# A change to a kernel

A Trainium2 kernel in raw Bass. Each change is traced through the code before it is run; then its result is given, and at the end why.

## The inputs

From the reference program:

~~~python
D_MODEL = 1024
BATCH = 1
SEQ = 512
DEPTH = 2
DEC_BATCH = 8
DEC_SEQ = 1
PAST_LEN = 256
PAGE_SIZE = 128
N_SUB = 3
POOL_WINDOWS = (2, 4, 8, 16)
POOL_GROUPS = 4
POOL_GROUP_DIM = D_MODEL // 16
POOL_WIDTH = POOL_GROUPS * POOL_GROUP_DIM
POOL_STATE = max(POOL_WINDOWS) - 1
HGRN_HEADS = 4
HGRN_K = 128
HGRN_V = D_MODEL // 16
HGRN_F_WIDTH = HGRN_HEADS * HGRN_K
HGRN_I_WIDTH = HGRN_HEADS * HGRN_V
HGRN_CHUNK = 64
F_FLOOR = 1e-30
N_HEADS = 8
N_KV_HEADS = 2
HEAD_DIM = 64
GROUP = N_HEADS // N_KV_HEADS
ATTN_WIDTH = N_HEADS * HEAD_DIM
KV_WIDTH = N_KV_HEADS * HEAD_DIM
IDX_HEADS = 4
IDX_DIM = 64
TOPK_MAX = 256
Q_BLOCK = 128
ROPE_THETA = 10000.0
ATTN_SCALE = HEAD_DIM ** -0.5
IDX_SCALE = (IDX_DIM * IDX_HEADS) ** -0.5
NEG_BIG = -1e30
N_BRANCH = 3
D_FF = 2816
EPS = 1e-6
IN_WIDTH = sum(IN_SPLITS)
kernel_name = 'hybrid_pool_hgrn2_dsa_macaron_step'
~~~

The reference program's inputs, by name, type and shape:

~~~text
x_prompt: float32 [1, 512, 1024]
x_sample: float32 [8, 1, 1024]
c_prompt: float32 [1, 1024]
c_sample: float32 [8, 1024]
cache_k: float32 [2, 20, 128, 2, 64]
cache_v: float32 [2, 20, 128, 2, 64]
cache_ki: float32 [2, 20, 128, 64]
page_table: int32 [8, 2]
state_pool: float32 [2, 8, 15, 256]
state_hgrn: float32 [2, 8, 4, 128, 64]
ada_w: float32 [2, 1024, 9216]
ada_b: float32 [2, 9216]
norm_g: float32 [2, 3, 1024]
ffn_wg: float32 [2, 2, 1024, 2816]
ffn_wu: float32 [2, 2, 1024, 2816]
ffn_wd: float32 [2, 2, 2816, 1024]
w_in: float32 [2, 1024, 5956]
pool_w: float32 [2, 4, 64, 64]
pool_scale: float32 [2, 256]
hgrn_lb: float32 [2, 512]
hgrn_onorm: float32 [2, 64]
q_norm: float32 [2, 64]
k_norm: float32 [2, 64]
w_ba: float32 [2, 256, 1024]
w_bb: float32 [2, 256, 1024]
w_bc: float32 [2, 512, 1024]
w_out: float32 [2, 1024, 1024]
~~~

## The kernel

This version passes the check below. Parts that the changes do not touch are left out, as marked.

~~~python
import numpy as np
import concourse.bass as bass
from concourse import mybir
from contextlib import ExitStack
F32 = mybir.dt.float32
F32R = mybir.dt.float32r
U32 = mybir.dt.uint32
I32 = mybir.dt.int32
ACT = mybir.ActivationFunctionType
ALU = mybir.AluOpType
AX = mybir.AxisListType
P = 128
DEPTH = 2
D_MODEL = 1024
KT = D_MODEL // P
SEQ = 512
NB = 8
COLS = SEQ + NB
HALF = COLS // 2
TT = SEQ // P
# ... lines 21 to 23 left out
N_SUB = 3
# ... lines 25 to 27 left out
HH, HK, HV = 4, 128, 64
HIW = HH * HV
NH, NKV, HD = 8, 2, 64
IDXH = 4
PAST = 256
PAGES = 2
LVIS = PAST + 1
TOP_PROMPT = 128
# ... lines 36 to 38 left out
IDX_SCALE = (HD * IDXH) ** -0.5
NEG_BIG = -1e30
TAKEN = -3e38
# ... lines 42 to 44 left out
SPLIT_PIECE = 512
SLOT = 2048
ROT = 15
CC = 1 + NB
# ... lines 49 to 51 left out
    for _h, _n in enumerate(UP):
# ... lines 53 to 58 left out
for _name, _n, _ in SEGMENTS:
# ... lines 60 to 64 left out
ADA_CHUNKS = 4
ADA_N = 384
ADA_SLOTS = 2 * KT
ADA_PARTS = 3
ADA_COLS = 256
ADA_Q = ADA_COLS // P
ADA_PIECES = (((0, 0, 640), (1, 0, 384)), ((0, 640, 512), (1, 384, 512)), ((0, 1152, 384), (1, 896, 640)))
# ... lines 72 to 78 stand in the diff
STREAM0, LOADS0, STREAM_SLOTS, PIECES, _at, _loads = {}, {}, {}, {}, 0, 0
for _name, _n, _pieces in STREAM:
    assert _n % 2 == 0
# ... lines 82 to 86 left out
for _name, _, _ in STREAM:
    COLUMNS.setdefault(_name, USED.get(_name, SLOT))
MIX = ("u", "hi", "H0", "aq0", "H1", "iq", "H2", "aq1", "H3", "kv", "thin", "hg")
BESIDE = ("aq0", "iq", "aq1", "kv")
# ... lines 91 to 100 left out
                                         ("merge", 9), ("merge", 10))]
# ... lines 102 to 113 stand in the diff
        if first <= i < first + per * STREAM_SLOTS[stage]:
            return (stage,) + divmod(i - first, per)
def values_at(s):
    return (s - 3) // 2 if s >= 3 and s % 2 == 1 else None
# ... lines 118 to 123 left out
for _s in range(STEPS + 2):
# ... lines 125 to 130 left out
for _name, _n in [("up00", 4 * UP[0]), ("down00", 2 * KT), ("up01", 4 * UP[1]), ("down01", 2 * KT),
                  ("mix", MIX_UNITS), ("ga0", 16), ("q0", 16), ("att", len(ATT_UNIT)), ("pc", 16),
                  ("out", 16),
                  ("up10", 4 * UP[0]), ("down10", 2 * KT), ("up11", 4 * UP[1]), ("down11", 2 * KT)]:
# ... lines 135 to 147 left out
ADA_GAPS = {1: range(53, 64), 2: range(64, 74), 3: range(88, 99), 4: range(125, 136), 5: range(136, 144)}
ADA_GAP_TURNS = {8: (0, "up10"), 11: (1, "up00"), 17: (1, "up10")}
ADA_RING = 9
ADA_STEP, ADA_TURN, ADA_LOAD = {}, {}, {}
for _n, _l, _stage, _s0, _s1 in ADA_HOSTS:
    for _slot in range(_s0, _s1):
        _i = _n + _slot - _s0
# ... lines 155 to 164 left out
    for _i, _place in enumerate(_places):
# ... lines 166 to 171 left out
    for sub in (2, 5):
# ... lines 173 to 179 left out
    pieces, at = [], 0
# ... lines 181 to 204 left out
def side_order():
    keys = []
    for l in range(DEPTH):
# ... lines 208 to 214 left out
        for hd in range(HH):
            keys.append((l, "level", hd, LEVELS[0]))
            if hd > 0:
                keys.append((l, "o", hd - 1))
            keys += [(l, "level", hd, lv) for lv in LEVELS[1:]]
# ... lines 220 to 226 stand in the diff
        keys += [(l, "s_probT",), (l, "s_o",), (l, "s_oT",)]
        keys += [(l, "norm", 2, n) for n in (0, 1)] + [(l, "ada", (9, 17)[l])]
    return keys
SIDE = {key: n for n, key in enumerate(side_order())}
# ... lines 231 to 276 left out
def build(nc, d):
    ctx = ExitStack()
    with ctx:
# ... lines 280 to 289 left out
        h_hi = sb("h_hi", [P, KT, SEQ + P], F32R)
        h_lo_at = cursor[0]
        h_lo = sb("h_lo", [P, KT, SEQ + P], F32R)
        raw = [sb(f"raw{j}", [P, SLOT]) for j in range(2)]
        w_hi = [sb(f"w_hi{j}", [P, SLOT], F32R) for j in range(2)]
# ... lines 295 to 297 left out
        ada_select = sb("ada_select", [P, ADA_CHUNKS, CC])
        ada_b = sb("ada_b", [P, DEPTH * N_SUB, 24])
        norm_g = sb("norm_g", [P, DEPTH * N_SUB, KT])
        cond = sb("cond", [P, KT, CC])
        ident = sb("ident", [P, P])
        ones = sb("ones", [P, P])
        lb = sb("lb", [P, DEPTH, HH])
        lb_rest = sb("lb_rest", [P, DEPTH, HH])
        lb_tmp = sb("lb_tmp", [P, 4, HH])
        onorm = sb("onorm", [P, DEPTH, HV])
        pool_scale = sb("pool_scale", [P, DEPTH, 2])
        col_select = sb("col_select", [P, 2 * NB - 1])
        spread_idx = sb("spread_idx", [NB, NB, IDXH])
        spread_heads = sb("spread_heads", [NB, NB * NH])
        gather_heads = sb("gather_heads", [NB * NH, NB])
        page_ids = sb("page_ids", [1, NB * PAGES], I32)
        x_tmp = sb("x_tmp", [P, NB])
        sqrt_warm = sb("sqrt_warm", [P, 1])
        eps = sb("eps", [P, 1])
        base = cursor[0]
        def area(name, shape, at, dt=F32):
            return sb(name, shape, dt, base + at)
        mid_hi = area("mid_hi", [P, UP[0], COLS], 0, F32R)
# ... lines 321 to 327 stand in the diff
        sq = area("sq", [P, COLS], 54400)
        sq_sum = area("sq_sum", [P, COLS], 56480)
        scaled = area("scaled", [P, KT, SEQ], 16640)
# ... lines 331 to 338 left out
        rot_ms = area("rot_ms", [P, 4, TT + 1, ROT], 15040)
# ... lines 340 to 347 left out
        rotT = area("rotT", [P, 8, COLS], 16640)
        vals = area("vals", [P, TT + 1, NKV * HD], 33280)
        wi = area("wi", [P, TT + 1, IDXH], 35840)
        rotT_s = area("rotT_s", [P, 8, NB], 35936)
# ... lines 352 to 378 left out
        o_ms = area("o_ms", [P, 4, TT + 1, HH], 93824)
# ... lines 380 to 382 left out
        score = area("score", [P, SEQ], 67808)
        work = area("work", [P, SEQ], 69856)
        mask = [area(f"mask{j}", [P, SEQ], 71904 + 2048 * j) for j in range(2)]
# ... lines 386 to 391 stand in the diff
        row_sum = area("row_sum", [P, NH], 97088)
        row_inv = area("row_inv", [P, NH], 97120)
        k_page = area("k_page", [P, NB, PAGES, P], 16640)
        v_page = area("v_page", [P, NB, PAGES, P], 24832)
# ... lines 396 to 403 stand in the diff
        work_s = area("work_s", [NB, LVIS], 89440)
# ... lines 405 to 417 left out
        part = area("part", [P, 2, HALF], 94880)
# ... lines 419 to 428 left out
        const_loaded = sem("const_loaded")
# ... lines 430 to 432 left out
        w_loaded = [sem(f"w_loaded{j}") for j in range(2)]
        head_split = [sem(f"head_split{j}") for j in range(2)]
# ... lines 435 to 443 left out
        side_full = sem("side_full")
# ... lines 445 to 452 left out
        root_ready = sem("root_ready")
        ms_ready = sem("ms_ready")
        scaled_ready = sem("scaled_ready")
        h_hi_ready = sem("h_hi_ready")
        h_lo_ready = sem("h_lo_ready")
# ... lines 458 to 480 left out
        rel_ready = sem("rel_ready")
        index_taken = sem("index_taken")
        logits_full = sem("logits_full")
# ... lines 484 to 488 left out
        causal_loaded = sem("causal_loaded")
# ... lines 490 to 517 left out
        def wait_side(eng, *key):
            n, b, _ = side_unit(*key)
            eng.wait_ge(side_full, n + 1)
            return bank[4 + b], side_taken[b]
        def wait_side_taken(eng, *key):
            n, b, use = side_unit(*key)
            eng.wait_ge(side_taken[b], use + 1)
# ... lines 525 to 528 left out
        def slot_loads(l, stage, r=0):
            return 16 * (LAYER_LOADS * l + LOADS0[stage] + PIECES[stage] * (r + 1))
# ... lines 531 to 539 left out
            def link(self, ins):
                ins.then_inc(self.sem, 1)
                self.n += 1
                self.eng.wait_ge(self.sem, self.n + self.extra)
# ... lines 544 to 571 left out
        def turn_outs(s):
            nk = (s // 4 + 1) * P
            if 2 * nk <= SEQ:
                return [bank[6][:, i * nk:(i + 1) * nk] for i in range(2)]
            return [bank[6 + i][:, 0:nk] for i in range(2)]
        def values_cols(k):
# ... lines 578 to 584 stand in the diff
        def rotate(chain_, step, xs, tmp, table):
            v = nc.vector
            hw, rows = HD // 2, xs.shape[2]
# ... lines 588 to 599 left out
        def _(sp):
            sp.dma_start(cond[:], d["cond"]).then_inc(cond_loaded, 16)
            def load_ada(n):
                kind, i = ada_buffer(n)
                sub, part, k = n // KT // ADA_PARTS, n // KT % ADA_PARTS, n % KT
                if ada_previous(n) is not None:
                    sp.wait_ge(ada_used, ada_previous(n) + 1)
                for half_, first, at, count in ada_pieces(n):
                    if kind == "gap" and i < 4:
                        dst = ada_low[:, 2 * i + at // SEQ, at % SEQ:at % SEQ + count]
                    else:
                        tile = ada_ring[i] if kind == "ring" else ada_first[i] if kind == "first" else ada_gap[i - 4]
# ... lines 612 to 632 stand in the diff
                sp.wait_ge(w_split[j], use + PRIMED)
                n = COLUMNS[stage]
                sp.dma_start(raw[j][:, 0:n],
                             d["w"][bass.ds(l * LAYER_SLOTS + SLOT0[stage] + 2 * r + j, 1), :, 0:n]
                             .rearrange("o p n -> p (o n)")).then_inc(w_loaded[j], 16)
# ... lines 638 to 648 left out
            def load_yab(l, stage, slot):
                j, first = slot % 2, 2 * (stage == "q1")
                sp.wait_ge(w_split[j], slot_use(l, stage, slot // 2) + PRIMED)
                sp.dma_start(raw[j][:, 0:KT * P].rearrange("p (t n) -> p t n", t=2),
                             d["w"][l * LAYER_SLOTS + BRANCH_SOURCE[first + slot]]
                             .rearrange("p (t n) -> p t n", t=2)[:, :, 0:KT * P // 2]).then_inc(w_loaded[j], 16)
            def load_yc(l, slot):
                j = slot % 2
                sp.wait_ge(w_split[j], slot_use(l, "pc", slot // 2) + PRIMED)
                for i in range(2):
# ... lines 659 to 668 stand in the diff
            def load_pages(l, dst, src, loaded):
                for n, page in enumerate(pages):
                    sp.dma_start(dst[:, n // PAGES, n % PAGES, :],
# ... lines 672 to 685 left out
            for l in range(DEPTH):
# ... lines 687 to 701 left out
# ... lines 702 to 708 stand in the diff
# ... lines 709 to 713 left out
                sp.wait_ge(mrg_lo_ready, 2 * KT * (l + 1))
# ... lines 715 to 774 left out
        def _(act):
# ... lines 776 to 781 stand in the diff
            act.wait_ge(lb_exp, 1)
            s.activation(lb_tmp[:, 0:2, :], lb_tmp[:, 0:2, :], ACT.Exp).then_inc(lb_exp, 1)
            def head(l, stage, r, j, filled):
                act.wait_ge(w_loaded[j], slot_loads(l, stage, r))
                if filled is not None:
                    act.wait_ge(main_full, filled)
                n = COLUMNS[stage]
                s.copy(w_hi[j][:, 0:n], raw[j][:, 0:n]).then_inc(head_split[j], 1)
# ... lines 790 to 836 left out
            def norm(sub):
                l, j3 = divmod(sub, N_SUB)
                md = mod[sub % N_SUB]
                if sub == 0:
                    last_square(0)
                for n, cols in ((0, slice(0, SEQ)), (1, slice(SEQ, COLS))):
                    src, _ = wait_side(act, l, "norm", j3, n)
# ... lines 844 to 859 stand in the diff
                    act.wait_ge(h_lo_ready, 9 * (sub + 1))
# ... lines 861 to 867 stand in the diff
                                 (windows_own[:], d["windows_own"])):
                    load_sp(dst, src).then_inc(pool_loaded, 16)
                load_sp(gamma[:], d["gamma"][l, 0:ROT:NH].partition_broadcast(P)).then_inc(rope_loaded, 16)
                load_sp(rope[:], d["rope"]).then_inc(rope_loaded, 16)
                load_sp(levels[:], d["levels"][:, 0:MASKED]).then_inc(levels_loaded, 16)
# ... lines 873 to 996 left out
            def gate_group(l, stage, slot, group):
                unit = main_unit(l, stage, 4 * slot + group)
                a, hf = divmod(group, 2)
                branch, n = (2, 2 * slot + a) if stage == "gc" else (a, slot + 4 * (stage == "ga1"))
                wait_main(act, unit)
                s.activation(gate_tile(branch, n)[:, half(hf)], bank[unit % 4][:, 0:HALF], ACT.Tanh, scale=0.5)\
                 .then_inc(main_taken[unit % 4], 1)
                if group == 3:
                    head_after(l, stage, slot)
            def turned(l, t):
                n = P if t < TT else NB
                for part_ in range(2):
                    src, done = wait_side(act, l, "rotT", t, part_)
                    s.copy(rotT[:, 4 * part_:4 * part_ + 4, t * P:t * P + n],
                           src[:, 0:4 * n].rearrange("p (g n) -> p g n", g=4)).then_inc(done, 1)
            def first_gates(l):
                act.wait_ge(rot_reduced, 4 * l + 3)
                wait_side_taken(act, l, "level", HH - 1, LEVELS[MASKED - 1])
# ... lines 1015 to 1023 stand in the diff
                act.dma_start(d["hgrn_s"][l], state_s[:].rearrange("p b h v -> p (b h v)")).then_inc(hgrn_s_stored, 16)
                for group in range(3):
                    gate_group(l, "ga0", 1, group)
                turned(l, 0)
                act.dma_start(d["k_out"][l], rot[:, :, 8:10, :].rearrange("p t h n -> p t (h n)")).then_inc(kv_stored, 16)
# ... lines 1029 to 1041 stand in the diff
                        s.copy(yab_hi[:, 2 + c, 0:SEQ], src[:, :]).then_inc(y_hi_ready, 1)
# ... lines 1043 to 1055 stand in the diff
                stage, slot, place = fill_place(i)
                if stage[0] == "q":
                    if place == 1:
                        head_after(l, stage, slot)
                    return
                if stage == "ga1" and place == 0:
                    for hf_ in range(2):
                        wait_unit_taken(act, partial_unit(l, slot, hf_))
                if stage == "gc" and place in (0, 2) and slot < 2:
                    for hf_ in range(2):
# ... lines 1066 to 1072 stand in the diff
                    s.activation(src, src, ACT.Relu, scale=IDX_SCALE).then_inc(rel_ready, 1)
            def exponents(l, step):
                t, p = divmod(step, 4)
                nk = (t + 1) * P
# ... lines 1077 to 1179 left out
        def _(dve):
# ... lines 1181 to 1200 left out
            def ada_rows(part):
                dve.wait_ge(ada_used, KT * (part + 1))
                v.tensor_copy(ada_row[:], ada_sums(part)).then_inc(ada_row_ready, 1)
# ... lines 1204 to 1228 left out
            def norm(sub):
                l, j3 = divmod(sub, N_SUB)
                md = mod[sub % N_SUB]
# ... lines 1232 to 1236 left out
                if sub > 0:
                    statistics(sub)
# ... lines 1239 to 1249 stand in the diff
                scale_tile(0)
                v.tensor_tensor(h_s[:], h_s[:], bc(rstd_s[:, 0:NB].unsqueeze(1), [P, KT, NB]), ALU.mult)\
                 .then_inc(done_s, 1)
                wait_side_taken(dve, l, "norm", j3, 1)
                v.tensor_tensor(h_s[:], h_s[:], md[:, 0:8, 1:CC], ALU.add).then_inc(scaled_ready, 1)
# ... lines 1255 to 1258 left out
                dve.wait_ge(h_hi_ready, 9 * sub + 2)
                v.tensor_tensor(h_lo[:, :, SEQ:COLS], h_s[:], h_hi[:, :, SEQ:COLS].bitcast(F32),
                                ALU.subtract).then_inc(h_lo_ready, 1)
                for k in range(2, KT):
                    scale_tile(k)
# ... lines 1264 to 1269 stand in the diff
                parts = []
                for n, cols in ((0, slice(0, SEQ)), (1, slice(SEQ, COLS))):
                    src, _ = wait_side(dve, l, "norm", j3, n)
                    dve.wait_ge(root_ready, roots + n + 1)
# ... lines 1274 to 1356 left out
            def rotary_step(l, name, step):
                if step == 0:
                    for u in range(3):
                        wait_unit_taken(dve, mix_unit(l, name, u))
                    if name != "iq":
                        square_sums(l, name, 1 if name == "aq0" else 2, rot_sq[:])
                else:
                    rotate(steps, step - 1, rot[:, :, rows_of[name], :], rot_tmp[:], rope if name == "iq" else rope_q)
# ... lines 1365 to 1398 left out
            def hgrn(l):
# ... lines 1400 to 1448 left out
                def finish(hd):
                    src, done = wait_side(dve, l, "delta", hd)
                    dl = src[:, 0:TT * HV].rearrange("p (c n) -> p c n", c=TT)
                    link(v.tensor_copy(chain[:, 0], dl[:, 0]))
                    for c in range(1, TT):
                        last = v.scalar_tensor_tensor(out=chain[:, c], in0=chain[:, c - 1], scalar=decay[:, hd % 2, c:c + 1],
                                                      in1=dl[:, c], op0=ALU.mult, op1=ALU.add)
                        if c < TT - 1:
                            link(last)
                    last.then_inc(done, 1)
                    wait_side_taken(dve, l, "delta", hd)
                    v.tensor_copy(state_p[:, hd], chain[:, TT - 1]).then_inc(chain_ready, 1)
                for hd in range(HH):
# ... lines 1462 to 1466 left out
                    for n in range(len(LEVELS) - 1):
# ... lines 1468 to 1478 stand in the diff
# ... lines 1479 to 1503 left out
                dve.wait_ge(root_ready, 8 * l + 6)
                newton_rsqrt(steps, o_ms[:, 0], o_ms[:, 1], o_ms[:, 2], o_ms[:, 3])
                ov = h_o[:].rearrange("p t h v -> p (t h) v")
                link(v.tensor_tensor(ov, ov, bc(o_ms[:, 3].rearrange("p t h -> p (t h)").unsqueeze(2),
                                               [P, (TT + 1) * HH, HV]), ALU.mult))
# ... lines 1509 to 1514 stand in the diff
                    if c < 2:
                        v.tensor_tensor(yab_lo[:, 2 + c, 0:SEQ], src[:, :], yab_hi[:, 2 + c, 0:SEQ].bitcast(F32),
                                        ALU.subtract).then_inc(done, 1)
# ... lines 1518 to 1552 stand in the diff
                dve.wait_ge(logits_full, STEPS * l + step + 1)
                if step >= 2:
                    dve.wait_ge(turn_full, TURNS[STEPS] * l + TURNS[step - 1])
# ... lines 1556 to 1560 left out
            def values_tail(l, k):
                unit = main_unit(l, "values", k)
                tiles, cols = values_cols(k)
                dve.wait_ge(y_hi_ready, Y_HEADS * l + 7 + k + 1)
                v.tensor_tensor(yc_lo[:, tiles, cols], bank[unit % 4][:, 0:2 * P].rearrange("p (c n) -> p c n", c=2),
# ... lines 1566 to 1589 stand in the diff
                    return
                n = 4 * (stage == "q1") + 2 * slot + place
                for hf in range(2):
# ... lines 1593 to 1606 left out
# ... lines 1607 to 1613 stand in the diff
                for n in range(NKV):
                    ps = slice(n * HD, (n + 1) * HD)
# ... lines 1616 to 1624 stand in the diff
# ... lines 1625 to 1664 left out
            def merge(l):
# ... lines 1666 to 1673 left out
                for i in range(2 * KT):
# ... lines 1675 to 1685 left out
                    if i > 0:
# ... lines 1687 to 1697 stand in the diff
                    sub = N_SUB * l + 2 * f
                    norm(sub)
# ... lines 1700 to 1719 left out
        def _(pe):
            mm = nc.tensor.matmul
            order = [0]
            def open_side(*key):
                n, b, use = side_unit(*key)
                assert n == order[0], (key, n, order[0])
                order[0] += 1
                if use > 0:
                    pe.wait_ge(side_taken[b], use)
                return bank[4 + b]
# ... lines 1730 to 2037 left out
            def gate_group(l, stage, slot, group):
                wait_slot(l, stage, slot // 2, slot % 2)
                unit = main_unit(l, stage, 4 * slot + group)
                take_unit(unit)
                a, hf = divmod(group, 2)
                product(bank[unit % 4][:, 0:HALF], [(a * KT + k, k) for k in range(KT)], weights(slot % 2),
                        moving(h_hi, h_lo, hf)).then_inc(main_full, 1)
# ... lines 2045 to 2053 left out
            def fill(l, i):
                stage, slot, place = fill_place(i)
                if stage[0] == "q":
                    yab_tile(l, stage, slot, place)
                else:
                    gate_group(l, stage, slot, place)
# ... lines 2060 to 2065 left out
            def first_gates(l):
# ... lines 2067 to 2079 left out
                last.then_inc(side_full, 1)
# ... lines 2081 to 2083 left out
                gate_group(l, "ga0", 1, 3)
# ... lines 2085 to 2092 stand in the diff
                    for t in range(TT):
                        src = h_o[:, t].rearrange("p h v -> p (h v)")
                        last = nc.tensor.transpose(out[:, t * P:(t + 1) * P], src[:, c * P:(c + 1) * P], ident[:])
                    last.then_inc(side_full, 1)
                out = open_side(l, "ybT", 2)
                for c in range(2):
# ... lines 2099 to 2112 stand in the diff
                if pairs:
# ... lines 2114 to 2120 stand in the diff
                              start=True, stop=True)
                last.then_inc(index_full, 1)
            def logits(l, step):
                t, p = divmod(step, 4)
                nk = (t + 1) * P
# ... lines 2126 to 2313 left out
        p, n, k, _ = w.shape
# ... lines 2315 to 2317 left out
        at = LAYER_SLOTS * l
# ... lines 2319 to 2416 left out
~~~

## The check

Each version is built for the chip and then run in the instruction-level simulator with its race detector on. The run must end, and the outputs must be finite and agree with the reference within bounds. A version can fail by a data race, a semaphore race, a deadlock, NaN or inf, wrong values, a read of memory that it has not written, or a refusal by the build. The simulator fills memory that was never written with NaN and refuses most reads of bytes that still belong to an earlier tile.

## Change 1, to the kernel above

~~~diff
--- before.py
+++ after.py
@@ -72,7 +72,7 @@
 ADA_RUNS = (((0, 0, 3), (3, 6, 2), (5, 3, 3)), ((0, 8, 1), (1, 12, 3), (4, 9, 3), (7, 15, 1)),
             ((0, 18, 3), (3, 16, 2), (5, 21, 3)))
 ADA_FIRST = 2 * KT
-ADA_STAT = 12
+ADA_STAT = 10
 STREAM = [("up00", 12, 1), ("down00", 8, 1), ("up01", 10, 1), ("down01", 8, 1),
           ("mix", 12, 1), ("ga0", 4, 2), ("q0", 2, 1), ("ga1", 4, 2), ("q1", 2, 1), ("gc", 4, 2), ("pc", 2, 2),
           ("out", 4, 1), ("up10", 12, 1), ("down10", 8, 1), ("up11", 10, 1), ("down11", 8, 1)]
@@ -102,12 +102,20 @@
 BRANCH_SOURCE = [SLOT0["merge"] + n for n in (2, 3, 7, 11)]
 STEPS = 4 * TT
 STEP_FILLS, _at = [], 4
-for _n in (1, 1, 1, 2, 2, 1, 2, 1, 1, 2, 1, 2, 1, 1, 1, 1, 2, 1):
+for _n in (1, 1, 1, 2, 1, 2, 1, 1, 2, 1, 2, 1, 1, 1, 2, 1, 1, 1):
     STEP_FILLS.append(range(_at, _at + _n))
     _at += _n
-SAMPLE_FILLS = ((28,), (29,), (30, 31), (32,), (33,), (34, 35), (36,), (37,), (38, 39))
-INDEX_AT = {0: (2, 0), 2: (2, 1), 4: (3, 0), 6: (3, 1)}
-INDEX_PAIRS = 2 * (TT - 1)
+SAMPLE_FILLS = ((27, 28), (29,), (30, 31), (32,), (33,), (34, 35), (36,), (37,), (38, 39))
+INDEX_AT = {4: (3, 0), 6: (3, 1)}
+INDEX_PAIRS = 2 * (TT - 2)
+EARLY_ROUNDS = 8
+ROUNDS_AT, MASK_AT = {}, {1: 1, 6: 2, 11: 3}
+for _t, _from, _steps in ((1, EARLY_ROUNDS, ((0, 4), (1, 4))), (2, 0, ((2, 3), (3, 3), (4, 3), (5, 3), (6, 4))),
+                          (3, 0, ((7, 3), (8, 3), (9, 3), (10, 3), (11, 4)))):
+    for _s, _n in _steps:
+        ROUNDS_AT[_s] = [(_t, _from + _i) for _i in range(_n)]
+        _from += _n
+    assert _from == TOP_PROMPT // 8
 TURNS = [min(s, 2 * 4) + 2 * max(0, s - 2 * 4) for s in range(STEPS + 1)]
 def fill_place(i):
     for stage, first, per in (("q0", 0, 2), ("ga1", 4, 4), ("q1", 20, 2), ("gc", 24, 4)):
@@ -220,7 +228,10 @@
             keys += [(l, "kbT", hd), (l, "delta", hd)]
         keys.append((l, "o", HH - 1))
         keys += [(l, "i_bcast", j) for j in range(4)] + [(l, "o_sample",)]
-        keys += [(l, "rotT", t, part) for t in range(TT + 1) for part in (0, 1)]
+        for t in range(TT + 1):
+            keys += [(l, "rotT", t, part) for part in (0, 1)]
+            if t >= TT - 1:
+                keys += [(l, "early", 2 * (t - TT + 1) + i) for i in range(2)]
         keys += [(l, "ybT", c) for c in (0, 1, 2)]
         keys += [(l, "kiT_page", j) for j in range(2)] + [(l, "s_index",), (l, "s_wsel",), (l, "s_score",)]
         keys += [(l, "kT_page", j) for j in range(4)] + [(l, "s_logits",)]
@@ -321,7 +332,8 @@
         mid_lo = area("mid_lo", [P, UP[0], COLS], 24960, F32R)
         silu_g = area("silu_g", [P, 2, HALF], 49920)
         ada_ring = [area(f"ada_ring{j}", [P, ADA_CHUNKS, ADA_COLS], 58560 + 4096 * j) for j in range(ADA_RING)]
-        ada_first = [area(f"ada_first{j}", [P, ADA_CHUNKS, ADA_COLS], 4096 * j) for j in range(ADA_FIRST - ADA_RING)]
+        ada_first = [area(f"ada_first{j}", [P, ADA_CHUNKS, ADA_COLS], at)
+                     for j, at in enumerate([4096 * n for n in range(4)] + [43392, 47488, 35104])]
         ada_gap = [area(f"ada_gap{j}", [P, ADA_CHUNKS, ADA_COLS], at)
                    for j, at in enumerate([4096 * n for n in range(4)] + [43392, 47488])]
         ada_low = sb("ada_low", [P, KT, SEQ + P], at=h_lo_at)
@@ -386,6 +398,8 @@
         probs = [area(f"probs{j}", [P, SEQ], at) for j, at in enumerate((76000, 78048, 61152, 92544))]
         probT = [area(f"probT{j}", [P, 2, TT, P], 84192 + 4096 * j) for j in range(2)]
         diag = [area(f"diag{j}", [P, P], 80096 + 512 * j) for j in range(4)]
+        score1 = area("score1", [P, 2 * P], 63712)
+        work1 = area("work1", [P, 2 * P], 64736)
         causal = area("causal", [P, SEQ], 82144)
         top8 = area("top8", [P, 8], 97024)
         row_min = area("row_min", [P, NH], 97056)
@@ -396,8 +410,8 @@
         ki_page = area("ki_page", [P, NB, PAGES, HD], 63712)
         kT_s = area("kT_s", [P, NB, LVIS], 67808)
         kiT_s = area("kiT_s", [HD, NB, LVIS], 76032)
-        q_blk = area("q_blk", [P, NB, NB, NKV, 4], 84256)
-        qi_blk = area("qi_blk", [HD, NB, NB, IDXH], 86304)
+        q_blk = area("q_blk", [P, NB, NB, NKV, 4], 8320)
+        qi_blk = area("qi_blk", [HD, NB, NB, IDXH], 10368)
         prob_s = area("prob_s", [NB * NH, LVIS], 87328)
         rel_s = area("rel_s", [NB * IDXH, LVIS], 87328)
         score_s = area("score_s", [NB, LVIS], 88384)
@@ -578,7 +592,6 @@
             return slice(k % 2, 4, 2), slice(k // 2 * P, (k // 2 + 1) * P)
         def newton_rsqrt(chain_, mean, rt, tmp, out):
             v = nc.vector
-            chain_.link(v.reciprocal(rt, rt))
             chain_.link(v.tensor_tensor(tmp, rt, rt, ALU.mult))
             chain_.link(v.scalar_tensor_tensor(out=tmp, in0=tmp, scalar=-0.5, in1=mean, op0=ALU.mult, op1=ALU.mult))
             chain_.link(v.scalar_tensor_tensor(out=out, in0=tmp, scalar=1.5, in1=rt, op0=ALU.add, op1=ALU.mult))
@@ -612,21 +625,9 @@
                         dst = tile[:].rearrange("p a n -> p (a n)")[:, at:at + count]
                     sp.dma_start(dst, d["ada"][sub * ADA_SLOTS + half_ * KT + k, :, first:first + count])\
                       .then_inc(ada_loaded[ada_semaphore(n)], 16)
-            for n in range(2):
-                load_ada(n)
-            for name, tile in (("ada_b", ada_b), ("norm_g", norm_g), ("ident", ident), ("hgrn_lb", lb),
-                               ("pool_scale", pool_scale), ("col_select", col_select),
-                               ("spread_idx", spread_idx), ("spread_heads", spread_heads),
-                               ("gather_heads", gather_heads), ("page_table", page_ids),
-                               ("ada_select", ada_select)):
-                src = d[name]
-                if name == "spread_idx":
-                    src = src.rearrange("b (c h) -> b c h", h=IDXH)
-                sp.dma_start(tile[:], src).then_inc(const_loaded, 16)
-            sp.dma_start(onorm[:], d["hgrn_onorm"].partition_broadcast(P)).then_inc(const_loaded, 16)
             for k in range(2):
                 sp.dma_start(x[:, 4 * k:4 * k + 4, :], d["x"][:, 4 * k:4 * k + 4, :]).then_inc(x_loaded, 16)
-            for n in range(2, 12):
+            for n in range(10):
                 load_ada(n)
             def load_w(l, stage, r, j):
                 use = slot_use(l, stage, r)
@@ -659,10 +660,10 @@
                     sp.dma_start(raw[j][:, i * KT * P:(i + 1) * KT * P].rearrange("p (t n) -> p t n", t=2),
                                  d["w"][l * LAYER_SLOTS + BRANCH_SOURCE[2 * slot + i]]
                                  .rearrange("p (t n) -> p t n", t=2)[:, :, KT * P // 2:]).then_inc(w_loaded[j], 16)
-            for j in range(2):
-                load_w(0, "up00", 0, j)
-                for n in range(12 + 2 * j, 14 + 2 * j):
-                    load_ada(n)
+            load_w(0, "up00", 0, 0)
+            for n in range(10, ADA_FIRST):
+                load_ada(n)
+            load_w(0, "up00", 0, 1)
             sp.wait_ge(const_loaded, 16 * 12)
             pages = [sp.value_load(page_ids[0:1, n:n + 1], min_val=0, max_val=d["cache_k"].shape[1] - 1)
                      for n in range(NB * PAGES)]
@@ -702,7 +703,7 @@
                 for slot in range(4):
                     load_gates(l, "gc", slot, ((2, 2 * slot), (2, 2 * slot + 1)))
                     if slot == 0:
-                        sp.wait_ge(side_full, SIDE[(l, "ybT", 2)] + 1)
+                        sp.wait_ge(logits_full, STEPS * l + 4)
                         load_pages(l, ki_page, d["cache_ki"], ki_loaded)
                 sp.wait_ge(rotT_copied, l + 1)
                 sp.wait_ge(logits_full, STEPS * (l + 1))
@@ -776,6 +777,15 @@
             steps = Chain(act, scalar_step)
             s = nc.scalar
             load_sp = act.dma_start
+            for name, tile in (("hgrn_lb", lb), ("ada_select", ada_select), ("ada_b", ada_b), ("norm_g", norm_g),
+                               ("ident", ident), ("pool_scale", pool_scale), ("col_select", col_select),
+                               ("spread_idx", spread_idx), ("spread_heads", spread_heads),
+                               ("gather_heads", gather_heads), ("page_table", page_ids)):
+                src = d[name]
+                if name == "spread_idx":
+                    src = src.rearrange("b (c h) -> b c h", h=IDXH)
+                load_sp(tile[:], src).then_inc(const_loaded, 16)
+            load_sp(onorm[:], d["hgrn_onorm"].partition_broadcast(P)).then_inc(const_loaded, 16)
             act.wait_ge(setup_done, 4)
             act.wait_ge(cond_loaded, 16)
             s.activation(cond[:], cond[:], ACT.Silu).then_inc(cond_ready, 1)
@@ -844,16 +854,23 @@
                     s.activation(root[:, cols], src[:, 0:cols.stop - cols.start], ACT.Abs_reciprocal_sqrt,
                                  scale=1.0 / D_MODEL, bias=eps[:]).then_inc(root_ready, 1)
                 if sub == 0:
-                    for j in range(2):
-                        head(0, "up00", 0, j, None)
-                roots[0] += 1
+                    head(0, "up00", 0, 0, None)
                 for k in range(KT):
                     act.wait_ge(scaled_ready, 9 * sub + (k + 2 if k else 1))
-                    s.activation(h_hi[:, k, 0:SEQ], scaled[:, k, :], ACT.Identity,
-                                 bias=md[:, k, 0:1]).then_inc(h_hi_ready, 1)
+                    if sub == 0:
+                        s.copy(h_hi[:, k, 0:SEQ], scaled[:, k, :]).then_inc(h_hi_ready, 1)
+                    else:
+                        s.activation(h_hi[:, k, 0:SEQ], scaled[:, k, :], ACT.Identity,
+                                     bias=md[:, k, 0:1]).then_inc(h_hi_ready, 1)
                     if k == 0:
                         act.wait_ge(scaled_ready, 9 * sub + 2)
                         s.copy(h_hi[:, :, SEQ:COLS], h_s[:]).then_inc(h_hi_ready, 1)
+                    if sub == 0 and 1 <= k <= 4:
+                        act.wait_ge(w_loaded[1], slot_loads(0, "up00"))
+                        cols = slice((k - 1) * SPLIT_PIECE, k * SPLIT_PIECE)
+                        last = s.copy(w_hi[1][:, cols], raw[1][:, cols])
+                        if k == 4:
+                            last.then_inc(head_split[1], 1)
                 if j3 == 1:
                     act.wait_ge(ada_used, ADA_GAPS[sub][-1] + 1)
                     mixer_loads(l)
@@ -861,7 +878,6 @@
                     for k in range(2):
                         load_sp(d["y"][:, 4 * k:4 * k + 4, :], x[:, 4 * k:4 * k + 4, :]).then_inc(x_stored, 16)
                     load_sp(state_in[:].rearrange("p b h v -> p (b h v)"), d["state_hgrn"][l]).then_inc(state_loaded, 16)
-            roots = [0]
             def mixer_loads(l):
                 for dst, src in ((windows[:], d["windows"]), (pool_past[:], d["state_pool"][l]),
                                  (pool_w[:], d["pool_w"][l]), (windows_past[:], d["windows_past"]),
@@ -1015,9 +1031,9 @@
                 load_sp(causal[:], d["causal"]).then_inc(causal_loaded, 16)
                 for group in range(4):
                     gate_group(l, "ga0", 0, group)
-                s.activation(sqrt_warm[:], ones[:, 0:1], ACT.Sqrt)
+                s.activation(sqrt_warm[:], ones[:, 0:1], ACT.Abs_reciprocal_sqrt)
                 act.wait_ge(ms_ready, 2 * l + 1)
-                s.activation(rot_ms[:, 1], rot_ms[:, 0], ACT.Sqrt).then_inc(root_ready, 1)
+                s.activation(rot_ms[:, 1], rot_ms[:, 0], ACT.Abs_reciprocal_sqrt).then_inc(root_ready, 1)
                 src, done = wait_side(act, l, "o_sample")
                 s.copy(h_o[0:NB, TT, :, :].rearrange("p h v -> p (h v)"), src[0:NB, 0:HIW]).then_inc(done, 1)
                 act.wait_ge(state_ready, l + 1)
@@ -1029,13 +1045,19 @@
                 act.dma_start(d["ki_out"][l], rot[:, :, 14, :]).then_inc(kv_stored, 16)
                 act.dma_start(d["v_out"][l], vals[:]).then_inc(kv_stored, 16)
                 gate_group(l, "ga0", 1, 3)
-                for t in range(1, TT + 1):
+                turned(l, 1)
+                gate_group(l, "ga0", 2, 0)
+                act.wait_ge(ms_ready, 2 * l + 2)
+                s.activation(o_ms[:, 1], o_ms[:, 0], ACT.Abs_reciprocal_sqrt).then_inc(root_ready, 1)
+                for t in range(2, TT + 1):
                     turned(l, t)
                     gate_group(l, "ga0", 2, t - 1)
-                act.wait_ge(ms_ready, 2 * l + 2)
-                s.activation(o_ms[:, 1], o_ms[:, 0], ACT.Sqrt).then_inc(root_ready, 1)
-                for group in range(4):
-                    gate_group(l, "ga0", 3, group)
+                    if t >= TT - 1:
+                        for i in range(2):
+                            src, _ = wait_side(act, l, "early", 2 * (t - TT + 1) + i)
+                            s.activation(src[:, 0:2 * P], src[:, 0:2 * P], ACT.Relu, scale=IDX_SCALE)\
+                             .then_inc(rel_ready, 1)
+                gate_group(l, "ga0", 3, 0)
                 for c in range(3):
                     src, _ = wait_side(act, l, "ybT", c)
                     if c < 2:
@@ -1043,13 +1065,15 @@
                     else:
                         s.copy(yab_hi[:, 2:4, SEQ:COLS], src[:, 0:2 * NB].rearrange("p (c n) -> p c n", c=2))\
                          .then_inc(y_hi_ready, 1)
+                for group in range(1, 4):
+                    gate_group(l, "ga0", 3, group)
                 act.wait_ge(kv_stored, 48 * (l + 1))
                 act.wait_ge(hgrn_p_stored, 16 * (l + 1))
                 act.wait_ge(hgrn_s_stored, 16 * (l + 1))
                 wait_side_taken(act, l, "ybT", 2)
-                relus(l, 1, 0)
+                relus(l, 2, 0)
                 fill(l, 0)
-                relus(l, 1, 1)
+                relus(l, 2, 1)
                 for i in range(1, 4):
                     fill(l, i)
             def fill(l, i):
@@ -1066,7 +1090,7 @@
                         wait_unit_taken(act, partial_unit(l, 4 + 2 * slot + place // 2, hf_))
                 gate_group(l, stage, slot, place)
             def relus(l, t, j):
-                pair = INDEX_PAIRS * l + 2 * (t - 1) + j
+                pair = INDEX_PAIRS * l + 2 * (t - 2) + j
                 act.wait_ge(index_full, pair + 1)
                 for h in (2 * j, 2 * j + 1):
                     src = index_bank(t, h)
@@ -1239,11 +1263,21 @@
                 rstd, done = wait_side(dve, l, "norm", j3, 0)
                 rstd_s, done_s = wait_side(dve, l, "norm", j3, 1)
                 def scale_tile(k):
+                    if sub == 0:
+                        if k >= UNIT_TILES:
+                            unit_tile(k)
+                        v.tensor_scalar(scaled[:, k, :], scaled[:, k, :], md[:, 8 + k, 0:1], md[:, k, 0:1],
+                                        ALU.mult, ALU.add).then_inc(scaled_ready, 1)
+                        return
                     v.scalar_tensor_tensor(out=scaled[:, k, :], in0=x[:, k, 0:SEQ], scalar=md[:, 8 + k, 0:1],
                                            in1=rstd[:, 0:SEQ], op0=ALU.mult, op1=ALU.mult).then_inc(scaled_ready, 1)
                 def low_tile(k):
                     dve.wait_ge(h_hi_ready, 9 * sub + (k + 2 if k else 1))
                     dve.wait_ge(scaled_ready, 9 * sub + (k + 2 if k else 1))
+                    if sub == 0:
+                        v.tensor_tensor(h_lo[:, k, 0:SEQ], scaled[:, k, :], h_hi[:, k, 0:SEQ].bitcast(F32),
+                                        ALU.subtract).then_inc(h_lo_ready, 1)
+                        return
                     v.scalar_tensor_tensor(out=h_lo[:, k, 0:SEQ], in0=scaled[:, k, :], scalar=md[:, k, 0:1],
                                            in1=h_hi[:, k, 0:SEQ].bitcast(F32),
                                            op0=ALU.add, op1=ALU.subtract).then_inc(h_lo_ready, 1)
@@ -1264,6 +1298,10 @@
                     low_tile(k - 1)
                 v.tensor_copy(sqrt_warm[:], rstd[:, 0:1]).then_inc(done, 1)
                 low_tile(KT - 1)
+            UNIT_TILES = 6
+            def unit_tile(k):
+                rstd, _ = wait_side(dve, 0, "norm", 0, 0)
+                link(v.tensor_tensor(scaled[:, k, :], x[:, k, 0:SEQ], rstd[:, 0:SEQ], ALU.mult))
             def statistics(sub):
                 l, j3 = divmod(sub, N_SUB)
                 roots = 8 * l + (0, 2, 6)[j3]
@@ -1468,11 +1506,15 @@
                         double(hd, n)
                         if n + 1 < MASKED:
                             scores(hd, n + 1)
-                        if hd > 0:
+                        if 0 < hd < HH - 1 or (hd == HH - 1 and n == 0):
                             rotary_step(l, BESIDE[hd - 1], n)
                     link(v.tensor_copy(decay[:, hd % 2], ends[-1][:]))
+                for step in (1, 2):
+                    rotary_step(l, BESIDE[HH - 2], step)
+                finish(HH - 1)
+                for step in (3, 4):
+                    rotary_step(l, BESIDE[HH - 2], step)
                 square_sums(l, "kv", 3, rot_sq[:, :, 0:2, :])
-                finish(HH - 1)
             def sample_state(l):
                 dve.wait_ge(state_loaded, 16 * (l + 1))
                 dve.wait_ge(side_full, SIDE[(l, "o", HH - 1)] + 1)
@@ -1509,6 +1551,9 @@
                 link(v.tensor_tensor(ov, ov, bc(onorm[:, l, :].unsqueeze(1), [P, (TT + 1) * HH, HV]), ALU.mult))
                 v.tensor_tensor(h_o[:].rearrange("p t h v -> p t (h v)"), h_o[:].rearrange("p t h v -> p t (h v)"),
                                 h_g[:], ALU.mult).then_inc(yb_ready, 1)
+                early_scores(l)
+                for n in range(EARLY_ROUNDS // 2):
+                    top_round(1, n)
                 for c in range(3):
                     src, done = wait_side(dve, l, "ybT", c)
                     dve.wait_ge(y_hi_ready, Y_HEADS * l + 4 + c + 1)
@@ -1518,35 +1563,47 @@
                     else:
                         v.tensor_tensor(yab_lo[:, 2:4, SEQ:COLS], src[:, 0:2 * NB].rearrange("p (c n) -> p c n", c=2),
                                         yab_hi[:, 2:4, SEQ:COLS].bitcast(F32), ALU.subtract).then_inc(done, 1)
+                for n in range(EARLY_ROUNDS // 2, EARLY_ROUNDS):
+                    top_round(1, n)
                 wait_side_taken(dve, l, "rotT", TT, 1)
                 v.tensor_copy(rotT_s[:], rotT[:, :, SEQ:COLS]).then_inc(rotT_copied, 1)
-                dve.wait_ge(causal_loaded, 16 * (l + 1))
                 make_mask(0)
-                scores_of(l, 1, 0)
+                scores_of(l, 2, 0)
                 fill(l, 0)
-                scores_of(l, 1, 1)
+                scores_of(l, 2, 1)
                 for i in range(1, 4):
                     fill(l, i)
+            def early_scores(l):
+                dve.wait_ge(causal_loaded, 16 * (l + 1))
+                for h in range(IDXH):
+                    src, done = wait_side(dve, l, "early", h)
+                    dve.wait_ge(rel_ready, (2 * INDEX_PAIRS + IDXH) * l + h + 1)
+                    v.scalar_tensor_tensor(out=score1[:], in0=src[:, 0:2 * P], scalar=wi[:, 1, h:h + 1],
+                                           in1=causal[:, SEQ - 2 * P:SEQ] if h == 0 else score1[:],
+                                           op0=ALU.mult, op1=ALU.add).then_inc(done, 1)
+                    wait_side_taken(dve, l, "early", h)
             def scores_of(l, t, j):
                 nk = (t + 1) * P
                 for h in (2 * j, 2 * j + 1):
-                    use = 2 * INDEX_PAIRS * l + IDXH * (t - 1) + h + 1
-                    dve.wait_ge(rel_ready, use)
+                    use = 2 * INDEX_PAIRS * l + IDXH * (t - 2) + h + 1
+                    dve.wait_ge(rel_ready, use + IDXH * (l + 1))
                     v.scalar_tensor_tensor(out=score[:, 0:nk], in0=index_bank(t, h), scalar=wi[:, t, h:h + 1],
                                            in1=causal[:, SEQ - nk:SEQ] if h == 0 else score[:, 0:nk],
                                            op0=ALU.mult, op1=ALU.add).then_inc(index_taken, 1)
                     dve.wait_ge(index_taken, use)
             def top_round(t, n):
                 nk = (t + 1) * P
-                src = score if n == 0 else work
+                dst = work1 if t == 1 else work
+                src = (score1 if t == 1 else score) if n == 0 else dst
                 link(v.max(top8[:], src[:, 0:nk]))
-                link(v.match_replace(out=work[:, 0:nk], in_to_replace=top8[:], in_values=src[:, 0:nk], imm_value=TAKEN))
+                link(v.match_replace(out=dst[:, 0:nk], in_to_replace=top8[:], in_values=src[:, 0:nk], imm_value=TAKEN))
             def make_mask(t):
                 nk = (t + 1) * P
                 if t == 0:
                     link(v.tensor_copy(mask[0][:, 0:nk], causal[:, SEQ - nk:SEQ]))
                 else:
-                    link(v.tensor_scalar(mask[t % 2][:, 0:nk], work[:, 0:nk], TAKEN, NEG_BIG, ALU.not_equal, ALU.mult))
+                    src = work1 if t == 1 else work
+                    link(v.tensor_scalar(mask[t % 2][:, 0:nk], src[:, 0:nk], TAKEN, NEG_BIG, ALU.not_equal, ALU.mult))
             def maxima(l, step):
                 t, p = divmod(step, 4)
                 nk = (t + 1) * P
@@ -1566,24 +1623,25 @@
                                 yc_hi[:, tiles, cols].bitcast(F32), ALU.subtract).then_inc(main_taken[unit % 4], 1)
             def prompt_attention(l):
                 for step in range(STEPS + 3):
-                    t, p = divmod(step, 4)
-                    rounds = range(4 * p, 4 * p + 4) if t + 1 < TT else range(0)
+                    p = step % 4
                     if step < STEPS:
                         maxima(l, step)
-                    for n in rounds:
-                        top_round(t + 1, n)
-                        if n % 4 == 0 and step in INDEX_AT:
+                    for i, (t, n) in enumerate(ROUNDS_AT.get(step, ())):
+                        top_round(t, n)
+                        if i == 0 and step in INDEX_AT:
                             scores_of(l, *INDEX_AT[step])
+                    if step in MASK_AT:
+                        make_mask(MASK_AT[step])
+                    if values_at(step - 1) is not None:
+                        values_tail(l, values_at(step - 1))
+                    if step < STEPS + 2:
+                        for i in STEP_FILLS[step]:
+                            fill(l, i)
                     if step < STEPS:
                         dve.wait_ge(probs_ready, 2 * (STEPS * l + step + 1))
                         v.reciprocal(row_inv[:, p:NH:4], row_sum[:, p:NH:4]).then_inc(inv_ready, 1)
-                    if values_at(step - 1) is not None:
-                        values_tail(l, values_at(step - 1))
-                    if p == 3 and t + 1 < TT:
-                        make_mask(t + 1)
-                    if step < STEPS + 2:
-                        for i in STEP_FILLS[step]:
-                            fill(l, i)
+                    if step == STEPS:
+                        sample_blocks(l)
             def fill(l, i):
                 stage, slot, place = fill_place(i)
                 if stage[0] != "q":
@@ -1607,7 +1665,7 @@
                     v.tensor_tensor(gate_tile(0, n)[:, half(hf)], bank[(unit - 1) % 4][:, 0:HALF], part[:, 0, :], ALU.add)\
                      .then_inc(main_taken[(unit - 1) % 4], 1)
                     wait_unit_taken(dve, unit - 1)
-            def sample_attention(l):
+            def sample_blocks(l):
                 v.memset(q_blk[:], 0.0)
                 link(v.memset(qi_blk[:], 0.0))
                 qd = q_blk[:].rearrange("p c b n g -> p (c b) n g")
@@ -1616,9 +1674,10 @@
                     v.tensor_copy(qd[ps, 0:NB * NB:NB + 1, n, :], rotT_s[ps, 0:4, :].rearrange("p g b -> p b g"))
                 qi = qi_blk[:].rearrange("p c b h -> p (c b) h")
                 for par in range(2):
-                    last = v.tensor_copy(qi[:, 0:NB * NB:NB + 1, par:IDXH:2],
-                                         rotT_s[par * HD:(par + 1) * HD, 5:7, :].rearrange("p g b -> p b g"))
+                    v.tensor_copy(qi[:, 0:NB * NB:NB + 1, par:IDXH:2],
+                                  rotT_s[par * HD:(par + 1) * HD, 5:7, :].rearrange("p g b -> p b g"))
                 v.tensor_copy(kT_s[:, :, PAST], rotT_s[:, 4, :])
+            def sample_attention(l):
                 v.tensor_copy(kiT_s[:, :, PAST], rotT_s[0:HD, 7, :]).then_inc(q_blk_ready, 1)
                 v.tensor_tensor(wi_exp[:], spread_idx[:], bc(wi[0:NB, TT, :].unsqueeze(1), [NB, NB, IDXH]),
                                 ALU.mult).then_inc(wi_exp_ready, 1)
@@ -1687,11 +1746,14 @@
                         tail(i - 1)
                 tail(2 * KT - 1)
                 dve.wait_ge(x_restored, 32 * (l + 1))
-            for which in range(2):
-                ada_rows(which)
-                ada_take(which)
-                if which == 0:
-                    statistics(0)
+            ada_rows(0)
+            ada_take(0)
+            statistics(0)
+            for k in range(UNIT_TILES - 1):
+                unit_tile(k)
+            ada_rows(1)
+            unit_tile(UNIT_TILES - 1)
+            ada_take(1)
             mids = 0
             for l in range(DEPTH):
                 for f in range(2):
@@ -2085,8 +2147,9 @@
                 for t in range(1, TT + 1):
                     turn_rotated(l, t)
                     gate_group(l, "ga0", 2, t - 1)
-                for group in range(4):
-                    gate_group(l, "ga0", 3, group)
+                    if t >= TT - 1:
+                        early_index(l, t - TT + 1)
+                gate_group(l, "ga0", 3, 0)
                 pe.wait_ge(yb_ready, l + 1)
                 for c in range(2):
                     out = open_side(l, "ybT", c)
@@ -2099,14 +2162,24 @@
                     src = h_o[0:NB, TT].rearrange("p h v -> p (h v)")
                     last = nc.tensor.transpose(out[:, c * NB:(c + 1) * NB], src[:, c * P:(c + 1) * P], ident[0:NB, 0:NB])
                 last.then_inc(side_full, 1)
+                for group in range(1, 4):
+                    gate_group(l, "ga0", 3, group)
                 for c in range(3):
                     wait_side_taken(pe, l, "ybT", c)
                 pe.wait_ge(ada_taken, (8, 17)[l])
-                index_pair(l, 1, 0)
+                index_pair(l, 2, 0)
                 fill(l, 0)
-                index_pair(l, 1, 1)
+                index_pair(l, 2, 1)
                 for i in range(1, 4):
                     fill(l, i)
+            def early_index(l, j):
+                for t in range(2):
+                    for part_ in range(2):
+                        wait_side_taken(pe, l, "rotT", t, part_)
+                for h in (2 * j, 2 * j + 1):
+                    rows = slice((h % 2) * HD, (h % 2 + 1) * HD)
+                    mm(open_side(l, "early", h)[:, 0:2 * P], rotT[rows, 5 + h // 2, P:2 * P], rotT[rows, 7, 0:2 * P],
+                       start=True, stop=True).then_inc(side_full, 1)
             def low_banks(l, turns, pairs):
                 if turns:
                     pe.wait_ge(turn_taken, TURNS[STEPS] * l + turns)
@@ -2114,7 +2187,7 @@
                     pe.wait_ge(index_taken, 2 * (INDEX_PAIRS * l + pairs))
             def index_pair(l, t, j):
                 nk = (t + 1) * P
-                low_banks(l, TURNS[max(0, 4 * (t - 2) + 2 * j - 1)], 2 * (t - 1) + j)
+                low_banks(l, TURNS[3 + 2 * j] if t == 3 else 0, 2 * (t - 2) + j)
                 for h in (2 * j, 2 * j + 1):
                     rows = slice((h % 2) * HD, (h % 2 + 1) * HD)
                     last = mm(index_bank(t, h), rotT[rows, 5 + h // 2, t * P:(t + 1) * P], rotT[rows, 7, 0:nk],
~~~

### Trace

1. Hunks in order.
- `ADA_STAT` goes from 12 to 10.
- `STEP_FILLS` now sums to 23. `SAMPLE_FILLS`, `INDEX_AT` and `INDEX_PAIRS` (6 to 4) change. `ROUNDS_AT` and `MASK_AT` are new.
- Four `early` side keys per layer are added after rotT tiles 3 and 4.
- `ada_first` moves. `score1` and `work1` are new at 63712 and 64736. `q_blk` and `qi_blk` move to 8320 and 10368.
- `newton_rsqrt` loses its reciprocal, and the ACT seeds become `Abs_reciprocal_sqrt`.
- Constant loads move to ACT, and the ada/w load order changes.
- The ki_page wait becomes `logits_full`.
- Norm 0 uses `unit_tile`, and the second weight head is split in four pieces.
- Gates, ybT and relus are reordered. Prompt rounds are rescheduled, and the tail of the hgrn loop is reordered.
- `sample_attention` is split, with `sample_blocks` at step 16.
- PE gains `early_index`.

2. Fill counts. `_at` starts at 4. The 18 entries give step 0: 4, step 3: 7–8, step 5: 10–11, step 12: 20, step 13: 21, step 14: 22–23, step 15: 24, step 16: 25, step 17: 26. `SAMPLE_FILLS` opens with 27 and 28 and ends at 39. Every fill from 0 to 39 occurs once.

3. Top-k rounds. Tile 1 runs rounds 0–7 early, then 8–11 and 12–15, and its mask is made at step 1. Tile 2 runs 3+3+3+3+4 = 16, mask at step 6. Tile 3 runs 3+3+3+3+4 = 16, mask at step 11. The masks are needed at steps 4, 8 and 12. `mask[0]` is rewritten at step 6, after tile 0 ended at step 3. `mask[1]` is rewritten at step 11, after tile 1 ended at step 7. `score` is rewritten for tile 3 at step 4, when tile 2 has moved to `work` since round 0 at step 2. `work` is handed over at step 7, after the mask of step 6.

4. Semaphore counts of the relus. Each layer gives 4 early plus 2·4 pair increments, 12 in all. The early wait is `(2 * INDEX_PAIRS + IDXH) * l + h + 1` = 12l+h+1. The later wait is 8l+4(t-2)+h+1+4(l+1), so l=0, t=2, h=0 gives 5 and l=1, t=3, h=3 gives 24. Both fit. `index_taken` has 8 per layer, and `index_pair` waits for 2(4l+2(t-2)+j): 0, 2, 4, 6. For tile 3, `TURNS[3 + 2 * j]` equals the old formula.

5. Side order. PE issues rotT(3), gate, early 0 and 1, rotT(4), gate, early 2 and 3, then ybT. The keys list exactly this, which `assert n == order[0]` demands. `side_unit` itself is left out.

6. Can the early banks deadlock? With three side banks, early 2 needs early 1 taken. DVE takes it in `early_scores`, after the h_o normalisation, which needs `root_ready` 8l+6. ACT now issues that root after `turned(l, 1)` and one gate, before any wait on early results. Had it stayed after all turns, there would be a cycle; the moved `act.wait_ge(ms_ready, 2 * l + 2)` removes it. PE is not held before early 0 by DVE's later work. ybT(2) waits for early 3, taken before DVE asks for ybT. The chain ends.

7. Early operands. `early_index` waits for rotT tiles 0 and 1, both parts, which covers columns 0:256. ACT applies the relu after the side is full, and DVE waits for `rel_ready`. Each score1 update is followed by `wait_side_taken`, so the read-modify chain has a completion wait; the Trainium skill's VectorE page says the DRAIN alone is not enough. PE's wait for ybT also covers early 3, since DVE waited for it first.

8. `score1` memory. 63712 + 1024 = 64736, and `work1` ends at 65760, inside ki_page (63712 to 67808). The page load waits for `logits_full` 16l+4. If logits of step 3 need maxima of step 2, DVE has passed make_mask(1) of step 1. The bank reuse of `logits` is left out, so this closes only on that condition. The addresses of `h_o` and `h_g` are also left out, so the start of score1's lifetime cannot be checked.

9. `sample_blocks` at step 16. `q_blk` is 2048 bytes, 8320 to 10368, and `qi_blk` follows to 11392. The printed tenants of that range are mid_hi and the ada buffers. The last q fill, 23, is at step 14, so if yab lies there its reads are over; its address is not printed.
`kT_s` spans 67808 to 76032 and shares 32 bytes with `probs[0]` (from 76000). Its element b=7, column PAST, is at 76028. Could PE still be turning step 14's probabilities? DVE has just run `values_tail(l, values_at(15))`, k=6, which waits on `y_hi_ready` behind PE's values of step 15. If the turn of step 14 precedes it in PE's order, the read is finished, since matmuls complete in program order. That PE loop is left out. `kiT_s`, which covers probs and diag, is still written only later.

10. Moving the reciprocal behind fills: does a DVE fill of step s need inv of step s? The visible waits are on main units, produced by PE fills. The turn of step s comes later in the pipeline by `turn_full ... TURNS[step - 1]`. No visible cycle appears.

11. Norm 0. The `ada_first` ranges are 0–16384, 35104–39200 and 43392–51584. They avoid `scaled` (16640 to 33024), which the early unit tiles write. Seven addresses match 16-9. Six unit tiles are linked before the in-place `tensor_scalar`; tiles 6 and 7 are linked inside `scale_tile`. The bias is now included in `scaled`, and both the ACT copy and `low_tile` drop it, so the split is the same sum. `ADA_STAT` 10 lies past the 8 chunks of part 0, which DVE takes before its statistics.

12. Weight head 1. Four pieces of 512 columns make 2048. The 12 slots for 2·12 column tiles fill whole slots, so all of raw is loaded. `head_split[1]` rises once, at k=4. Where GpSimd splits that slot is left out.

13. Newton. The seed is now 1/sqrt, and tmp = -0.5·r²·mean, out = (tmp+1.5)·r is the right step. Only rot_ms and o_ms are visibly fed with the old square root, and both change.

14. Constants. There are 11 loads plus onorm, 12·16, equal to SP's wait. ACT issues them before its first wait, so SP cannot starve. In hgrn, the last head runs step 0 in the loop and 1 to 4 after it; the old trip count, `len(LEVELS) - 1`, rests on an unprinted list.

15. Weighing. Counts, orders and capacities on printed lines agree. The riskiest new access is the early kT_s write onto the last bytes of `probs[0]`, held by the `values_tail` wait, with score1's placement next. A pass is forecast, with a data race as the main alternative.

Verdict before the run: it passes the check (chance of passing: 66 in 100).

### Result

The version failed with a data race.

~~~text
RaceCondition: Single-core race (core 0)
WRITE(kT_s_196) without proper synchronization with prior op READ(probs0_176) which is PE instruction #6181, but this WRITE is only synchronized with PE instructions through #6180.
Prior Instruction I-17220 :  PE Matmult wait:S[index_taken]>=8 out=[dt.float32@bank6_set:[[512, 128], [1, 128]]] in=[dt.float32@diag0_182_set:[[128, 128], [1, 128]], dt.float32@probs0_176_set:[[512, 128], [1, 128]]] start_tensor_calc=True stop_tensor_calc=True tile_size=(128, 128) tile_position=(0, 0) 
Current Instruction I-7076 : DVE TensorCopy out=[dt.float32@kT_s_196_set+256:[[2056, 128], [257, 8]]] in=[dt.float32@rotT_s_139_set+32:[[64, 128], [1, 8]]] 
~~~

## Trying a fix

Step 9 found this pair. The message's READ of `probs0`, PE #6181, is likely step 14's first turn; the DVE WRITE of `kT_s` is held only through #6180, so `values_tail` k=6 precedes that turn. The copy belongs in `sample_attention`, behind `values_tail` k=7, which consumes steps 14 and 15.

~~~diff
--- before.py
+++ after.py
@@ -1677,6 +1677,6 @@
                     v.tensor_copy(qi[:, 0:NB * NB:NB + 1, par:IDXH:2],
                                   rotT_s[par * HD:(par + 1) * HD, 5:7, :].rearrange("p g b -> p b g"))
+            def sample_attention(l):
                 v.tensor_copy(kT_s[:, :, PAST], rotT_s[:, 4, :])
-            def sample_attention(l):
                 v.tensor_copy(kiT_s[:, :, PAST], rotT_s[0:HD, 7, :]).then_inc(q_blk_ready, 1)
                 v.tensor_tensor(wi_exp[:], spread_idx[:], bc(wi[0:NB, TT, :].unsqueeze(1), [NB, NB, IDXH]),
~~~

The copy again follows the whole prompt loop and sits directly before the `kiT_s` copy that raises `q_blk_ready`, the placement that passed before the change. No semaphore count changes and no wait is added, so no cycle can arise. The early `q_blk` and `qi_blk` writes at 8320 and 10368 stay. The remaining risk is a second race that this one hid, in layer 1 or around the page loads and `score1`. Chance of passing: 80 in 100.

The patched version passed the check.

The run confirms that the `kT_s` copy behind the prompt loop passes the check; the patched version was not run on a chip. It cures the fault without an added wait and gives up one copy's place in `sample_blocks`. The message shows that no wait of DVE before the copy, that of `values_tail` k=6 included, covers the turn; it does not show that this tail always precedes the turn. That PE's k=6 product stands before the turn and its k=7 product after it rests partly on left-out PE lines. The early `q_blk` and `qi_blk` writes remain, and no run tested them alone.

## Why change 1 failed

The rule that decides the case is in the Trainium skill's architecture overview: engines synchronize only through semaphores. A DVE write is therefore ordered only behind PE reads that a wait of DVE covers. Before the change, the copy stood after the prompt loop, whose step 18 runs `values_tail` for k=7. On a chip an early write would put a key value in place of a probability; not run.

The trace in hindsight. Step 9 found the exact byte, 76028, and the right question, then left it on a condition: "If the turn of step 14 precedes it in PE's order, the read is finished". That order was never shown, and printed lines speak against it. `(s - 3) // 2` gives k=6 at step 15 and k=7 at step 17, one product per two steps. Sixteen steps over eight products likely leave steps 14 and 15 to k=7, so k=6 needs nothing of step 14.

The explicit wait agrees: `dve.wait_ge(turn_full, TURNS[STEPS] * l + TURNS[step - 1])` at step 15 counts TURNS[14] = 8 + 2·6 = 20 in layer 0, the turns up to step 13. A wait of the same form at step 16 would cover step 14, but `maxima` stands behind `if step < STEPS`.

Step 15 then called the access "held by the `values_tail` wait", although step 9 had made that conditional. It also placed the write on "the last bytes of `probs[0]`"; the shared bytes are the first 32 of `probs[0]` and the last 32 of `kT_s`. The access named as riskiest was the one that raced, and the named alternative, a data race, was the result. The patched version passed with that one copy moved back.

To carry over. When a write moves earlier into a pipelined loop and its buffer overlaps another by even a few bytes, find the waits executed before the new place and count up to which step's reads they cover, especially past the guard that ends the loop's regular waits.
